# A change to a kernel

A Trainium2 kernel in Tile. Each change is traced through the code before it is run; then its result is given, and at the end why.

## The inputs

From the reference program:

~~~python
D_MODEL = 1024
BATCH = 1
SEQ = 512
DEPTH = 2
D_MIX = D_MODEL
CONV_DIM = D_MIX // 2
CONV_GROUPS = 8
CONV_WIDTH = 31
GLA_HEADS = 4
GLA_VAL_DIM = D_MIX // 2
GLA_HEAD_V = GLA_VAL_DIM // GLA_HEADS
GLA_KEY_DIM = GLA_VAL_DIM // 2
GLA_HEAD_K = GLA_KEY_DIM // GLA_HEADS
GATE_RANK = 16
GATE_TAU = 16.0
GLA_CHUNK = 64
IN_COLS = 2 * CONV_DIM + 2 * GLA_KEY_DIM + 2 * GLA_VAL_DIM + GATE_RANK
MEM_LEN = 256
X_HEADS = 4
X_HEAD_DIM = D_MODEL // X_HEADS
D_FF = int(math.ceil(8 * D_MODEL / 3 / 256) * 256)
DEEPNORM_ALPHA = (2 * DEPTH) ** 0.25
DEEPNORM_BETA = (8 * DEPTH) ** -0.25
LN_EPS = 1e-5
kernel_name = "hybrid_conv_gla_deepnorm_trunk"
_drawn_inputs = setup_inputs
def setup_inputs(seed: int = 0) -> dict:
    key = jax.random.key(seed)
    ks = jax.random.split(key, 24)
    nrm = lambda k, shape, scale: jax.random.normal(k, shape, jnp.float32) * scale
    gain = lambda k, shape: 1.0 + nrm(k, shape, 0.02)
    L = DEPTH
    return {
        "x": nrm(ks[0], (BATCH, SEQ, D_MODEL), 1.0),
        "mem": nrm(ks[1], (BATCH, MEM_LEN, D_MODEL), 1.0),
        "ln0_g": gain(ks[2], (D_MODEL,)),
        "ln0_b": nrm(ks[3], (D_MODEL,), 0.02),
        "w_in": nrm(ks[4], (L, D_MODEL, IN_COLS), D_MODEL ** -0.5),
        "w_a2": nrm(ks[5], (L, GATE_RANK, GLA_KEY_DIM), GATE_RANK ** -0.5),
        "b_a": nrm(ks[6], (L, GLA_KEY_DIM), 0.01),
        "conv_w": nrm(ks[7], (L, CONV_WIDTH, CONV_DIM), CONV_WIDTH ** -0.5),
        "conv_b": nrm(ks[8], (L, CONV_DIM), 0.02),
        "conv_ln_g": gain(ks[9], (L, CONV_DIM)),
        "conv_ln_b": nrm(ks[10], (L, CONV_DIM), 0.02),
        "gla_norm_g": gain(ks[11], (L, GLA_HEAD_V)),
        "w_mix_out": nrm(ks[12], (L, D_MIX, D_MODEL), DEEPNORM_BETA * D_MIX ** -0.5),
        "ln1_g": gain(ks[13], (L, D_MODEL)),
        "ln1_b": nrm(ks[14], (L, D_MODEL), 0.02),
        "w_xq": nrm(ks[15], (L, D_MODEL, D_MODEL), D_MODEL ** -0.5),
        "w_xkv": jnp.concatenate([
            nrm(ks[16], (L, D_MODEL, D_MODEL), D_MODEL ** -0.5),
            nrm(jax.random.fold_in(ks[16], 1), (L, D_MODEL, D_MODEL), DEEPNORM_BETA * D_MODEL ** -0.5)], axis=-1),
        "w_xo": nrm(ks[17], (L, D_MODEL, D_MODEL), DEEPNORM_BETA * D_MODEL ** -0.5),
        "ln2_g": gain(ks[18], (L, D_MODEL)),
        "ln2_b": nrm(ks[19], (L, D_MODEL), 0.02),
        "w_ffn_in": nrm(ks[20], (L, D_MODEL, 2 * D_FF), D_MODEL ** -0.5),
        "w_ffn_out": nrm(ks[21], (L, D_FF, D_MODEL), DEEPNORM_BETA * D_FF ** -0.5),
        "ln3_g": gain(ks[22], (L, D_MODEL)),
        "ln3_b": nrm(ks[23], (L, D_MODEL), 0.02),
    }
def setup_inputs(seed=0):
    import zlib
    import numpy as np
    out = dict(_drawn_inputs(seed))
    spreads = {}
    factors = {'b_a': 8.0, 'conv_b': 6.678, 'conv_ln_g': 24.45, 'conv_ln_b': 24.628, 'gla_norm_g': 21.96}
    for name, (base, spread) in spreads.items():
        noise = np.random.default_rng([zlib.crc32(name.encode()), seed]).standard_normal(out[name].shape)
        drawn = base * np.exp(spread * noise) if base else spread * noise
        out[name] = __import__('jax').numpy.asarray(drawn.astype(out[name].dtype))
    for name, factor in factors.items():
        out[name] = (out[name] * factor).astype(out[name].dtype)
    return out
~~~

## The kernel

This version passes the check below. Parts that the changes do not touch are left out, as marked.

~~~python
from contextlib import ExitStack
import numpy as np
import concourse.bacc as _bacc
import concourse.bass as bass
import concourse.tile as _tile
from concourse import mybir
from concourse._compat import with_exitstack
from concourse.bass_utils import run_bass_kernel_spmd
from concourse.masks import make_identity
F32 = mybir.dt.float32
F32R = mybir.dt.float32r
I32 = mybir.dt.int32
U8 = mybir.dt.uint8
AF = mybir.ActivationFunctionType
ALU = mybir.AluOpType
AX = mybir.AxisListType
P = 128
T = 512
D = 1024
L = 2
NT = T // P
NK = D // P
CD = 512
CW = 31
DFF = 2816
MEM = 256
CH = 64
RANK = 16
NCH = T // CH
XH = 4
ALPHA = (2 * L) ** 0.25
EPS = 1e-5
TAU = 16.0
QSCALE = 0.125
XSCALE = 1.0 / 16.0
RING = 4
NBLK = 15
RAW = 4
TMP = 4
EVB = 6
HP = 1500
NR = CW + 5
VS = (256.0 / 3.0) ** 2
BANKS = {"acc": 4, "tr": 2, "cv": 2}
@with_exitstack
def trunk(ctx: ExitStack, tc, a, out):
    nc = tc.nc
    PE, ACT, DVE, POOL = nc.tensor, nc.scalar, nc.vector, nc.gpsimd
    const = ctx.enter_context(tc.tile_pool(name="const", bufs=1))
    lay = ctx.enter_context(tc.tile_pool(name="lay", bufs=1))
    small = ctx.enter_context(tc.tile_pool(name="small", bufs=4))
    tmp = ctx.enter_context(tc.tile_pool(name="tmp", bufs=TMP))
    evp = ctx.enter_context(tc.tile_pool(name="evp", bufs=EVB))
    stage = ctx.enter_context(tc.tile_pool(name="stage", bufs=RAW))
    quad = ctx.enter_context(tc.tile_pool(name="quad", bufs=4))
    ring = ctx.enter_context(tc.tile_pool(name="ring", bufs=RING))
    blk = ctx.enter_context(tc.tile_pool(name="blk", bufs=NBLK))
    psum = ctx.enter_context(tc.tile_pool(name="psum", bufs=2, space=bass.MemoryType.PSUM))
    def f(ap):
        return ap.bitcast(F32)
    def bank(name, tag="acc"):
        return psum.tile([P, 512], F32, tag=tag, name=name, bufs=BANKS[tag])
    def block(shape, dt, name):
        return blk.tile(shape, dt, tag="b", name=name)
    def quarter(shape, name):
        return quad.tile(shape, F32, tag="s", name=name)
    ident = const.tile([P, P], F32, name="ident")
    make_identity(nc, ident)
    causal = const.tile([P, CH], U8, name="causal")
    causal_f = const.tile([P, CH], F32, name="causal_f")
    POOL.memset(causal_f, 1.0)
    for i in range(2):
        POOL.affine_select(
            out=causal_f[i * CH:(i + 1) * CH], in_=causal_f[i * CH:(i + 1) * CH], pattern=[[1, CH]], base=0,
            channel_multiplier=-1, compare_op=ALU.is_ge, fill=0.0,
        )
    DVE.tensor_copy(causal, causal_f)
    reset = const.tile([P, T], F32, name="reset")
    DVE.memset(reset, 1.0)
    DVE.memset(reset[:, 0::CH], 0.0)
    junk = const.tile([P, P], F32, name="junk")
    h = [const.tile([P, D], F32, name=f"h{i}") for i in range(NT)]
    def split(hi, lo, src, eng=DVE):
        ACT.activation(hi, src, AF.Copy)
        eng.tensor_sub(lo, src, f(hi))
    wlo = [[POOL, DVE], 0]
    def wlo_engines(*engs):
        wlo[0], wlo[1] = engs, 0
    def wlo_next():
        e = wlo[0][wlo[1] % len(wlo[0])]
        wlo[1] += 1
        return e
    def new_hT(name):
        return [[block([P, 4, T], F32R, f"hT{j}{i}_{name}") for i in range(2)] for j in range(2)]
    def mov_hT(hT):
        return lambda kt: (hT[0][kt // 4][:, kt % 4, :], hT[1][kt // 4][:, kt % 4, :])
    def wchunk(src, nk, ncol, name, resident=False):
        raw = stage.tile([P, 1024], F32, tag="raw", name=f"raw_{name}")
        rv = raw.rearrange("p (k c) -> p k c", k=nk)
        nc.sync.dma_start(rv, src.rearrange("(k p) c -> p k c", p=P))
        if resident:
            w = block([P, 2, 1024], F32R, f"w_{name}")
        else:
            w = ring.tile([P, 2, 1024], F32R, tag="w", name=f"w_{name}")
        split(w[:, 0, :], w[:, 1, :], raw, wlo_next())
        return (
            w[:, 0, :].rearrange("p (k c) -> p k c", k=nk),
            w[:, 1, :].rearrange("p (k c) -> p k c", k=nk),
        )
    def mm3(o, lh, ll, rh, rl, start, stop):
        PE.matmul(o, lh, rh, start=start, stop=False)
        PE.matmul(o, lh, rl, start=False, stop=False)
        PE.matmul(o, ll, rh, start=False, stop=stop)
    def rstd_of(v, n, name):
        y = small.tile([P, n], F32, tag=f"ny{n}", name=f"y_{name}")
        t = small.tile([P, n], F32, tag=f"nt{n}", name=f"t_{name}")
        s = small.tile([P, n], F32, tag=f"ns{n}", name=f"s_{name}")
        DVE.tensor_scalar(y.bitcast(I32), v.bitcast(I32), -0.5, 1597463007.0 - 2.0 ** 31, ALU.mult, ALU.add)
        def vyy():
            if n > 1:
                DVE.tensor_mul(t, y, v)
                DVE.tensor_mul(t, t, y)
            else:
                DVE.scalar_tensor_tensor(t, y, v, y, ALU.mult, ALU.mult)
# ... lines 125 to 130 left out
    def bcast_row(dst, src_row, n, q):
        q.dma_start(dst, src_row.unsqueeze(0).to_broadcast([P, n]))
    def load_gb(g, b, name, q=nc.sync):
        gb = block([P, 2, D], F32, f"gb_{name}")
        bcast_row(gb[:, 0, :], g, D, q)
        bcast_row(gb[:, 1, :], b, D, q)
        return gb
    def ln_stats(tt, name, n=2):
        return small.tile([P, n, 6], F32, tag=f"st{n}", name=f"st_{name}{tt}")
    def layer_norm(tt, st, gb, name, hT=None, store=None):
        ht = h[tt]
        mv = small.tile([P, 2], F32, tag="mv", name=f"mv_{name}{tt}")
        DVE.bn_aggr(mv, st)
        v = small.tile([P, 1], F32, tag="v", name=f"v_{name}{tt}")
        DVE.tensor_scalar(v, mv[:, 1:2], EPS, VS, ALU.add, ALU.mult)
        tail = store is not None and tt == NT - 1
        for i in range(2):
            s = slice(i * 512, (i + 1) * 512)
            DVE.scalar_tensor_tensor(
                ht[:, s], ht[:, s], mv[:, 0:1], gb[:, 0, s], ALU.subtract, ALU.mult)
        y = rstd_of(v, 1, f"{name}{tt}")
        for i in range(2):
            for c0 in range(i * 512, (i + 1) * 512, 256 if tail else 512):
                s = slice(c0, c0 + (256 if tail else 512))
                DVE.scalar_tensor_tensor(ht[:, s], ht[:, s], y, gb[:, 1, s], ALU.mult, ALU.add)
                if store is not None:
                    (nc.scalar if c0 % 512 else nc.sync).dma_start(store[:, s], ht[:, s])
            if hT is None:
                continue
            pt = bank(f"lt_{name}{tt}_{i}", tag="tr")
            for k in range(4):
                c = (i * 4 + k) * P
                PE.transpose(pt[:, k * P:(k + 1) * P], ht[:, c:c + P], ident)
            pv = pt.rearrange("p (k t) -> p k t", k=4)
            if callable(hT):
                hT(i, tt, pv)
                continue
            ts_ = slice(tt * P, (tt + 1) * P)
            split(hT[0][i][:, :, ts_], hT[1][i][:, :, ts_], pv)
    def proj_feat(w, mov, specs, name, n=T, halves=False):
        work = []
        for si, (c0, ncol, evac) in enumerate(specs):
# ... lines 173 to 176 left out
            work.append((kk, wcs, banks, evac))
        parts = [(0, n // 2), (n // 2, n)] if halves else [(0, n)]
        for t0, t1 in parts:
            for kk, wcs, banks, evac in work:
                for ci, (wh, wl) in enumerate(wcs):
                    for m, bk in enumerate(banks):
                        ms = slice(m * P, (m + 1) * P)
                        for k in range(kk):
                            kt = ci * kk + k
                            mh, ml = mov(kt)
                            mm3(bk[:, t0:t1], wh[:, k, ms], wl[:, k, ms], mh[:, t0:t1],
                                ml[:, t0:t1], kt == 0, kt == NK - 1)
                if t1 == n:
                    with tc.high_priority(offset=HP):
                        for m, bk in enumerate(banks):
                            evac(m, bk[:, :n])
    def proj_tok(w, mov, c0, evac, name, groups=((0, 1), (2, 3))):
        wcs = [wchunk(w[ci * 2 * P:(ci + 1) * 2 * P, c0:c0 + 512], 2, 512, f"{name}{ci}") for ci in range(4)]
        for grp in groups:
            banks = {tt: bank(f"pt_{name}_{tt}") for tt in grp}
            for ci, (wh, wl) in enumerate(wcs):
                for tt in grp:
                    tsl = slice(tt * P, (tt + 1) * P)
                    for k in range(2):
                        kt = ci * 2 + k
                        mh, ml = mov(kt)
                        mm3(banks[tt], mh[:, tsl], ml[:, tsl], wh[:, k, :], wl[:, k, :],
                            kt == 0, kt == NK - 1)
            with tc.high_priority(offset=HP):
                for tt in grp:
                    evac(tt, banks[tt])
            yield
    def run(gen):
        for _ in gen:
            pass
    def out_proj(w, stat, name, scale, norm=None, fin=False):
        nk = len(stat)
        wcs = [wchunk(w[k * P:(k + 1) * P, :], 1, D, f"{name}{k}", resident=k >= RING) for k in range(nk)]
        for tt in range(NT):
            tsl = slice(tt * P, (tt + 1) * P)
            last = tt == NT - 1
            cols = ((0, 512), (512, 768), (768, D)) if last and fin else ((0, 512), (512, D))
            bks = [bank(f"po_{name}_{tt}_{c}") for c in range(len(cols))]
            order = [(k, c) for c in range(len(cols)) for k in range(nk)] if last else \
                [(k, c) for k in range(nk) for c in range(len(cols))]
            for k, c in order:
                wh, wl = wcs[k]
                cs = slice(*cols[c])
                mm3(bks[c][:, :cols[c][1] - cols[c][0]], stat[k][0][:, tsl], stat[k][1][:, tsl],
                    wh[:, 0, cs], wl[:, 0, cs], k == 0, k == nk - 1)
            sw = 256 if last and fin else 512
            st = ln_stats(tt, name, D // sw) if norm is not None else None
            for c, (c0, c1) in enumerate(cols):
                DVE.scalar_tensor_tensor(h[tt][:, c0:c1], h[tt][:, c0:c1], scale, bks[c][:, :c1 - c0],
                                         ALU.mult, ALU.add)
                if norm is not None:
                    for x0 in range(c0, c1, sw):
                        DVE.bn_stats(st[:, x0 // sw, :], h[tt][:, x0:x0 + sw])
            if norm is not None:
                norm(tt, st)
    def add_into(dst, src):
        POOL.dma_start(dst, src, accum_op=ALU.add)
    class Quads:
        def __init__(self, name):
            self.name = name
            self.b = {(i, t): block([P, 2, 4, 256], F32R, f"B{i}{t}_{name}") for t in range(2) for i in range(2)}
            self.raw = {n: quarter([P, 4, 256], f"q{n}_{name}") for n in ("11", "21", "12")}
            self.d = {n: block([P, 2, 4, 256], F32R, f"{n}_{name}") for n in ("T3", "T1", "T2", "T4")}
            self.late = []
        def split_t(self, n, src, s, neg=False):
            hi, lo = self.d[n][:, 0, :, s], self.d[n][:, 1, :, s]
            if neg:
                ACT.activation(hi, src, AF.Copy, scale=-1.0)
                DVE.scalar_tensor_tensor(lo, src, -1.0, f(hi), ALU.mult, ALU.subtract)
            else:
                split(hi, lo, src)
        def take(self, i, tt, pv):
            s = slice((tt % 2) * P, (tt % 2 + 1) * P)
            b = self.b[i, tt // 2]
            r11, r21, r12 = (self.raw[n][:, :, s] for n in ("11", "21", "12"))
            split(b[:, 0, :, s], b[:, 1, :, s], pv)
            if tt < 2:
                ACT.activation((r11, r21)[i], pv, AF.Copy)
            elif i == 0:
                ACT.activation(r12, pv, AF.Copy)
                DVE.tensor_sub(r11, r11, pv)
                self.split_t("T1", r11, s)
            else:
                DVE.tensor_add(r11, r11, pv)
                DVE.tensor_sub(r12, pv, r12)
                def rest():
                    DVE.tensor_sub(r21, r11, r21)
                    self.split_t("T3", r12, s)
                    self.split_t("T2", r11, s, neg=True)
                    self.split_t("T4", r21, s)
                self.late.append(rest)
        def combine(self):
            for rest in self.late:
                rest()
            self.t = [self.d[n] for n in ("T3", "T1", "T2", "T4")]
    def load_quarter(w, kh, c0, name, raw=None):
        if raw is None:
            raw = stage.tile([P, 1024], F32, tag="raw", name=f"raw_{name}")
        nc.sync.dma_start(raw.rearrange("p (k c) -> p k c", k=4),
                          w[kh * 512:(kh + 1) * 512, c0:c0 + 256].rearrange("(k p) c -> p k c", p=P))
        return raw
    def split_quarter(raw, name):
        w = ring.tile([P, 2, 4, 256], F32R, tag="w", name=f"w_{name}")
        flat = w.rearrange("p j k c -> p j (k c)")
        split(flat[:, 0], flat[:, 1], raw)
        return w
    def swiglu_plain(w, q, j, ph, pl, name):
        ws = [[split_quarter(load_quarter(w, kh, c0, f"g{c0}{kh}_{name}"), f"g{c0}{kh}_{name}") for kh in range(2)]
              for c0 in (j * P, DFF + j * P)]
        banks = [[bank(f"pp_f{j}{g}{m}_{name}") for m in range(2)] for g in range(2)]
        for t in range(2):
            for g in range(2):
                for kh in range(2):
                    for m in range(2):
                        ms = slice(m * P, (m + 1) * P)
                        for k in range(4):
                            mm3(banks[g][m][:, t * 256:(t + 1) * 256], ws[g][kh][:, 0, k, ms], ws[g][kh][:, 1, k, ms],
                                q.b[kh, t][:, 0, k, :], q.b[kh, t][:, 1, k, :],
                                kh == 0 and k == 0, kh == 1 and k == 3)
        out = []
        with tc.high_priority(offset=HP):
            for m in range(2):
                sg = tmp.tile([P, T], F32, tag="t", name=f"sg{j}{m}_{name}")
                ACT.activation(sg, banks[0][m], AF.Silu)
                DVE.tensor_mul(sg, sg, banks[1][m])
                split(ph[:, m, :], pl[:, m, :], sg)
                out.append((ph[:, m, :], pl[:, m, :]))
        return out
    def swiglu_seven(w, q, j, ph, pl, i0, name):
        n = lambda s: f"{s}{j}_{name}"
        cg, cu = j * P, DFF + j * P
        s1, s2, s3 = (quarter([P, 1024], n(f"s{i}")) for i in range(1, 4))
        r11 = load_quarter(w, 0, cg, n("a11"))
        load_quarter(w, 0, cu, n("s1"), s1)
        r22 = load_quarter(w, 1, cu, n("a22"))
        r12 = load_quarter(w, 1, cg, n("a12"))
        w1 = split_quarter(r11, n("a11"))
        DVE.tensor_add(s3, s1, r11)
        add_into(s1, r22)
        DVE.tensor_add(s2, s1, r11)
        w7 = split_quarter(s3, n("s3"))
        w6 = split_quarter(s2, n("s2"))
        add_into(s2, r12)
        w2 = split_quarter(r12, n("a12"))
        w5 = split_quarter(s1, n("s1"))
        w3 = split_quarter(s2, n("s4"))
        w4 = split_quarter(r22, n("a22"))
        t3, t1, t2, t4 = q.t
        def product(wq, b, banks, start, stop):
            for m in range(2):
                ms = slice(m * P, (m + 1) * P)
                for k in range(4):
                    wh, wl, bh, bl = wq[:, 0, k, ms], wq[:, 1, k, ms], b[:, 0, k, :], b[:, 1, k, :]
                    o = banks[m][:, :256]
                    PE.matmul(o, wh, bh, start=start and k == 0, stop=False, skip_group_check=True)
                    PE.matmul(o, wh, bl, start=False, stop=False, skip_group_check=True)
                    PE.matmul(o, wl, bh, start=False, stop=stop and k == 3, skip_group_check=True)
        def banks_of(s, tag):
            return [bank(n(f"{s}{m}"), tag=tag) for m in range(2)]
        def two(pool, cols, tag, s):
            return [pool.tile([P, cols], F32, tag=tag, name=n(f"{s}{m}")) for m in range(2)]
        def copies(s):
            x = two(evp, 256, "e", s)
            for m in range(2):
                ACT.activation(x[m], X[m][:, lo], AF.Copy)
            return x
        lo, hi = slice(0, 256), slice(256, 512)
        X = banks_of("fx", "acc")
        product(w1, q.b[0, 0], X, True, False)
        with tc.high_priority(offset=HP):
            x = copies("x")
        W = banks_of("fw", "cv")
        product(w7, t3, W, True, False)
        product(w6, t2, X, False, False)
        with tc.high_priority(offset=HP):
            u2 = copies("u2")
        Y = banks_of("fy", "tr")
        product(w2, q.b[1, 0], Y, True, True)
        with tc.high_priority(offset=HP):
            sg = two(tmp, T, "t", "sg")
            for m in range(2):
                DVE.tensor_add(sg[m][:, lo], Y[m][:, lo], x[m])
                ACT.activation(sg[m][:, lo], sg[m][:, lo], AF.Silu)
        product(w5, t1, X, False, False)
        with tc.high_priority(offset=HP):
            u4 = copies("u4")
            uu = two(tmp, T, "t", "uu")
            for m in range(2):
                DVE.tensor_add(uu[m][:, hi], W[m][:, lo], u4[m])
        product(w3, q.b[1, 1], X, False, True)
        with tc.high_priority(offset=HP):
            for m in range(2):
                ACT.activation(sg[m][:, hi], X[m][:, lo], AF.Silu)
        product(w4, t4, W, False, True)
        out = []
        with tc.high_priority(offset=HP):
            for m in range(2):
                DVE.tensor_add(uu[m][:, lo], W[m][:, lo], u2[m])
            for m in range(2):
                DVE.scalar_tensor_tensor(sg[m], sg[m], -1.0, uu[m], ALU.mult, ALU.mult)
                split(ph[:, i0 + m, :], pl[:, i0 + m, :], sg[m])
                out.append((ph[:, i0 + m, :], pl[:, i0 + m, :]))
        return out
    def mem_T(name):
        mT = [block([P, NK, MEM], F32R, f"mT{j}_{name}") for j in range(2)]
        mraws = block([P, 2, D], F32, f"mem_{name}")
        for mt in range(2):
            nc.sync.dma_start(mraws[:, mt, :], a["mem"][0, mt * P:(mt + 1) * P, :])
        for mt in range(2):
            mraw = mraws[:, mt, :]
            for i in range(2):
                pt = bank(f"mt{mt}{i}_{name}", tag="tr")
                for k in range(4):
                    PE.transpose(pt[:, k * P:(k + 1) * P], mraw[:, (i * 4 + k) * P:(i * 4 + k + 1) * P], ident)
                ks, ms_ = slice(i * 4, i * 4 + 4), slice(mt * P, (mt + 1) * P)
                split(mT[0][:, ks, ms_], mT[1][:, ks, ms_], pt.rearrange("p (k t) -> p k t", k=4))
        return lambda kt: (mT[0][:, kt, :], mT[1][:, kt, :])
    def new_K(l):
        return [block([P, NK, MEM], F32R, f"KT{j}_{l}") for j in range(2)]
    def mem_K(l, mT, KT, pr):
        proj_feat(a["w_xkv"][l], mT,
                  [(pr * 256, 256, lambda m, ps: split(KT[0][:, pr * 2 + m, :], KT[1][:, pr * 2 + m, :], ps))],
                  f"xk{pr}_{l}", n=MEM)
    def new_V(l):
        return [block([P, 2, D], F32R, f"V{j}_{l}") for j in range(2)]
    def mem_V(l, mT, V, c):
        cs = slice(c * 512, (c + 1) * 512)
        run(proj_tok(a["w_xkv"][l], mT, D + c * 512,
                     lambda mt, ps: split(V[0][:, mt, cs], V[1][:, mt, cs], ps), f"xv{c}_{l}", groups=((0, 1),)))
    def load_x(*tts):
        for tt in tts:
            nc.sync.dma_start(h[tt], a["x"][0, tt * P:(tt + 1) * P, :])
    lnrow = const.tile([2 * NK, P], F32, name="lnrow")
    nc.scalar.dma_start(lnrow[0:NK, :], a["ln0_g"].rearrange("(k p) -> k p", p=P))
    nc.scalar.dma_start(lnrow[NK:2 * NK, :], a["ln0_b"].rearrange("(k p) -> k p", p=P))
    mT = mem_T("0")
    pl = bank("lncol_ps", tag="tr")
    PE.transpose(pl[:, :2 * NK], lnrow, ident[:2 * NK, :2 * NK])
    lncol = const.tile([P, 2 * NK], F32, name="lncol")
    DVE.tensor_copy(lncol, pl[:, :2 * NK])
    KT = new_K(0)
# ... lines 423 to 429 left out
    with tc.high_priority(offset=HP):
        for tt in range(NT):
# ... lines 432 to 434 left out
            mv = small.tile([P, 2], F32, tag="mv", name=f"mv_ln0{tt}")
            DVE.bn_aggr(mv, st)
            v0 = small.tile([P, 1], F32, tag="v", name=f"v_ln0{tt}")
            DVE.tensor_scalar(v0, mv[:, 1:2], EPS, VS, ALU.add, ALU.mult)
            y0 = rstd_of(v0, 1, f"ln0{tt}")
            b0 = small.tile([P, 1], F32, tag="b0", name=f"b_ln0{tt}")
            DVE.scalar_tensor_tensor(b0, mv[:, 0:1], -1.0, y0, ALU.mult, ALU.mult)
            ACT.activation(h[tt], h[tt], AF.Identity, scale=y0, bias=b0)
        for k in range(NK):
# ... lines 444 to 446 left out
            xf = tmp.tile([P, T], F32, tag="t", name=f"xf{k}")
            ACT.activation(xf, pt, AF.Identity, scale=lncol[:, k:k + 1], bias=lncol[:, NK + k:NK + k + 1])
            split(hT[0][k // 4][:, k % 4, :], hT[1][k // 4][:, k % 4, :], xf)
    def residual0():
        gb = load_gb(a["ln0_g"], a["ln0_b"], "ln0")
        for tt in range(NT):
            POOL.tensor_mul(h[tt], h[tt], gb[:, 0, :])
            POOL.tensor_add(h[tt], h[tt], gb[:, 1, :])
    w2 = lay.tile([6 * RANK, 256], F32R, name="w2")
    chan = lay.tile([P, 4, NR], F32, name="chan")
    for l in range(L):
        n_ = lambda s: f"{s}_{l}"
        w_in = a["w_in"][l]
        rows = stage.tile([NR, CD], F32, tag="raw", name=n_("rows"))
# ... lines 461 to 469 left out
        nba = lay.tile([P, 2], F32, name=n_("nba"), tag="nba")
# ... lines 471 to 482 left out
        dec = small.tile([P, 2, NCH], F32, tag="dec", name=n_("dec"), bufs=1)
        def conv_in(half):
            def ev_g(m, ps):
                ACT.activation(u[:, half * 2 + m, :], ps, AF.Sigmoid)
            def ev_a(m, ps):
                DVE.tensor_mul(u[:, half * 2 + m, :], u[:, half * 2 + m, :], ps)
            proj_feat(w_in, mov, [(CD + half * 256, 256, ev_g), (half * 256, 256, ev_a)], n_(f"c{half}"),
                      halves=half == 0 and l > 0)
        def conv_taps(half):
            cts = range(half * 2, half * 2 + 2)
            cv = {ct: bank(n_(f"cv{ct}"), tag="cv") for ct in cts}
            with tc.high_priority(offset=-100000):
                for s in range(CW):
                    for ct in cts:
# ... lines 497 to 499 left out
                        else:
                            DVE.scalar_tensor_tensor(cv[ct][:, s:], u[:, ct, :T - s], wj, cv[ct][:, s:], ALU.mult, ALU.add)
                for ct in cts:
                    ACT.activation(accs[ct // 2][:, ct % 2, :], cv[ct], AF.Copy)
        def gates():
            R2 = 2 * RANK
            wraw = stage.tile([P, 256 + NK * RANK], F32, tag="raw", name=n_("wa_raw"))
# ... lines 507 to 510 left out
            wa = tmp.tile([P, NK, 2, RANK], F32R, tag="t", name=n_("wa"))
            split(wa[:, :, 0, :], wa[:, :, 1, :], waraw)
            ACT.activation(w2, wraw[:3 * R2, :256], AF.Copy)
            DVE.tensor_sub(w2[2 * R2:], wraw[2 * R2:3 * R2, :256], f(w2[2 * R2:]))
            pal = bank(n_("al"))
            for kt in range(NK):
                for j in range(2):
                    PE.matmul(pal[:R2, :], wa[:, kt].rearrange("p j c -> p (j c)"), mov(kt)[j],
                              start=(kt == 0 and j == 0), stop=(kt == NK - 1 and j == 1))
            a_sb = tmp.tile([3 * R2, T], F32R, tag="t", name=n_("a_sb"))
            with tc.high_priority(offset=HP):
                ACT.activation(a_sb[:R2], pal[:R2], AF.Copy)
                ACT.activation(a_sb[2 * R2:], pal[:R2], AF.Copy)
                DVE.tensor_sub(a_sb[R2:2 * R2], pal[:R2], f(a_sb[:R2]))
            nl, ab, bc = qe, ke, dk[:, 1]
            for hp in range(2):
                pz = bank(n_(f"pz{hp}"), tag="tr")
                PE.matmul(pz, w2[:, hp * P:(hp + 1) * P], a_sb, start=True, stop=True)
                ACT.activation(nl[:, hp, :], pz, AF.Relu, bias=nba[:, hp:hp + 1], scale=-1.0)
                ACT.activation(ab[:, hp, :], pz, AF.Abs, bias=chan[:, hp, 34:35])
            ACT.activation(ab, ab, AF.Exp, scale=-1.0)
            ACT.activation(ab, ab, AF.Ln, bias=1.0)
            DVE.tensor_add(nl, nl, ab)
            for hp in range(2):
                DVE.tensor_tensor_scan(bc[:, hp, :], reset, nl[:, hp, :], 0.0, ALU.mult, ALU.add)
            ACT.activation(qe, bc, AF.Exp, scale=-1.0 / TAU)
            ACT.activation(ke, bc, AF.Exp, scale=1.0 / TAU)
            bcv = bc.rearrange("p h (n c) -> p (h n) c", c=CH)
            DVE.tensor_sub(kd.rearrange("p h (n c) -> p (h n) c", c=CH), bcv,
                           bcv[:, :, CH - 1:CH].to_broadcast([P, 2 * NCH, CH]))
            ACT.activation(kd, kd, AF.Exp, scale=1.0 / TAU)
            DVE.tensor_copy(dec, qe[:, :, CH - 1::CH])
        conv_in(0)
        if l > 0:
            mT = mem_T(f"{l}")
            KT = new_K(l)
# ... lines 547 to 550 left out
        def ev_q(m, ps):
            DVE.scalar_tensor_tensor(qe[:, m, :], ps, QSCALE, qe[:, m, :], ALU.mult, ALU.mult)
        def ev_k(m, ps):
            DVE.tensor_mul(ke[:, m, :], ps, ke[:, m, :])
            DVE.tensor_mul(kd[:, m, :], ps, kd[:, m, :])
        proj_feat(w_in, mov, [(1280, 256, ev_k), (1024, 256, ev_q)], n_("qk"))
        for hp in range(2):
            pt = bank(n_(f"kdt{hp}"), tag="tr")
            for tt in range(NT):
                PE.transpose(pt[:, tt * P:(tt + 1) * P], kd[:, hp, tt * P:(tt + 1) * P], ident)
            ACT.activation(kdT[:, hp].rearrange("p a b -> p (a b)"), pt, AF.Copy)
        if l == 0:
            residual0()
        v = block([P, NT, 512], F32, n_("v"))
        run(proj_tok(w_in, mov, 1536, lambda tt, ps: ACT.activation(v[:, tt, :], ps, AF.Copy), n_("v")))
        S = block([P, NCH, 2, P], F32, n_("S"))
        for g in range(2):
# ... lines 568 to 591 left out
        def conv_norm():
            for g in range(2):
                mv2 = small.tile([P, 2, 2], F32, tag="mv2", name=n_(f"mv2{g}"), bufs=2)
                v2 = small.tile([P, 2], F32, tag="v2", name=n_(f"v2{g}"), bufs=2)
                b2 = small.tile([P, 2], F32, tag="b2", name=n_(f"b2{g}"), bufs=2)
                pts = []
                for i in range(2):
# ... lines 599 to 603 left out
                    st = small.tile([P, 6], F32, tag="st1", name=n_(f"cst{tt}"))
# ... lines 605 to 615 left out
            for ct in range(4):
# ... lines 617 to 619 left out
                sl_ = tmp.tile([P, T], F32, tag="t", name=n_(f"csl{ct}"))
# ... lines 621 to 624 left out
        def ev_r(tt, ps):
            ACT.activation(gr[:, tt, :], ps, AF.Silu)
        gr = block([P, NT, 512], F32, n_("gr"))
        proj_r = proj_tok(w_in, mov, 2048, ev_r, n_("r"))
        def gla_pair(g):
# ... lines 630 to 665 left out
            ms = small.tile([P, 8], F32, tag="ms", name=n_(f"ms{g}"), bufs=2)
# ... lines 667 to 671 left out
            for ti in range(2):
                tt = g * 2 + ti
                tsl = slice(tt * P, (tt + 1) * P)
                og = tmp.tile([P, T], F32, tag="t", name=n_(f"og{tt}"))
# ... lines 676 to 686 left out
        V = new_V(l)
# ... lines 688 to 696 left out
        with tc.high_priority(offset=HP):
# ... lines 698 to 700 left out
        stat = [(cUh[:, i, :], cUl[:, i, :]) for i in range(4)] + [(cOh[:, i, :], cOl[:, i, :]) for i in range(4)]
# ... lines 702 to 707 left out
        oT = [(block([P, 4, T], F32R, n_(f"oTh{i}")), block([P, 4, T], F32R, n_(f"oTl{i}"))) for i in range(2)]
        def xq(hds, halves=False):
            qs = [block([P, 2, 2, T], F32R, n_(f"xq{hd}")) for hd in hds]
            proj_feat(w_q, mov, [(hd * 256, 256, lambda m, ps, q=q: split(q[:, 0, m, :], q[:, 1, m, :], ps))
                                 for hd, q in zip(hds, qs)], n_(f"xq{hds[0]}"), halves=halves)
            return qs
        def scores(hd, qh):
            pt_ = [bank(n_(f"pT{hd}_{m}"), tag="tr") for m in range(2)]
            for t2 in range(2):
# ... lines 717 to 724 left out
                mx = small.tile([P, 2], F32, tag="mx", name=n_(f"mx{hd}{t2}"))
                DVE.reduce_max(mx, s3, axis=AX.X)
                DVE.tensor_scalar(mx, mx, -XSCALE, None, ALU.mult)
                ssum = small.tile([P, 2], F32, tag="ss", name=n_(f"ss{hd}{t2}"))
                p_ = tmp.tile([P, 2, MEM], F32, tag="t", name=n_(f"p{hd}{t2}"))
# ... lines 730 to 733 left out
                for ti in range(2):
                    DVE.tensor_scalar(p_[:, ti, :], p_[:, ti, :], ssum[:, ti:ti + 1], None, ALU.mult)
                    tt = t2 * 2 + ti
                    for m in range(2):
                        PE.transpose(pt_[m][:, tt * P:(tt + 1) * P], p_[:, ti, m * P:(m + 1) * P], ident)
            PT = block([P, 2, 2, T], F32R, n_(f"PT{hd}"))
            for m in range(2):
                split(PT[:, 0, m, :], PT[:, 1, m, :], pt_[m])
            return PT
        def attn_out(hd, PT):
            oh, ol = oT[hd // 2]
            for e in range(2):
                po = bank(n_(f"o{hd}{e}"), tag="cv" if hd == XH - 1 else "acc")
                es = slice(hd * 256 + e * P, hd * 256 + (e + 1) * P)
                for m in range(2):
                    mm3(po, V[0][:, m, es], V[1][:, m, es], PT[:, 0, m, :], PT[:, 1, m, :], m == 0, m == 1)
                i = (hd % 2) * 2 + e
                split(oh[:, i, :], ol[:, i, :], po)
        q0, q1 = xq((0, 1), halves=True)
        pt0 = scores(0, q0)
        q2, = xq((2,))
# ... lines 755 to 762 left out
        gb2 = load_gb(a["ln2_g"][l], a["ln2_b"][l], n_("ln2"))
        stat = [(oT[i // 4][0][:, i % 4, :], oT[i // 4][1][:, i % 4, :]) for i in range(8)]
        quads = Quads(n_("ln2"))
        out_proj(a["w_xo"][l], stat, n_("xo"), ALPHA,
                 norm=lambda tt, st: layer_norm(tt, st, gb2, n_("ln2"), quads.take))
        quads.combine()
        w_fi, w_fo = a["w_ffn_in"][l], a["w_ffn_out"][l]
        for part, (j0, nj) in enumerate(((0, 8), (8, 8), (16, 6))):
            pT = []
            for j in range(j0, j0 + nj, 2):
                if (j - j0) % 4 == 0:
                    ph = block([P, 4, T], F32R, n_(f"ph{j}"))
                    pl = block([P, 4, T], F32R, n_(f"pl{j}"))
                if j == 0:
                    pT += swiglu_plain(w_fi, quads, j, ph, pl, f"{l}")
                else:
                    pT += swiglu_seven(w_fi, quads, j, ph, pl, (j - j0) % 4, f"{l}")
            norm = None
            if part == 2:
                gb3 = load_gb(a["ln3_g"][l], a["ln3_b"][l], n_("ln3"))
                hT = new_hT(n_("ln3")) if l < L - 1 else None
                def norm(tt, st):
                    layer_norm(tt, st, gb3, n_("ln3"), hT,
                               store=out[0, tt * P:(tt + 1) * P, :] if l == L - 1 else None)
            out_proj(w_fo[j0 * P:(j0 + nj) * P, :], pT, n_(f"fo{part}"), ALPHA if part == 0 else 1.0, norm=norm,
                     fin=part == 2 and l == L - 1)
_NAMES = [
    "x", "mem", "ln0_g", "ln0_b", "w_in", "w_a2", "b_a", "conv_w", "conv_b", "conv_ln_g", "conv_ln_b",
    "gla_norm_g", "w_mix_out", "ln1_g", "ln1_b", "w_xq", "w_xkv", "w_xo", "ln2_g", "ln2_b",
    "w_ffn_in", "w_ffn_out", "ln3_g", "ln3_b",
]
def kernel(**inputs):
    arrays = {n: np.ascontiguousarray(np.asarray(inputs[n])) for n in _NAMES}
    nc = _bacc.Bacc("TRN2", target_bir_lowering=False, num_devices=1, dynamic_dma_scratch_size=1024)
    aps = {
        n: nc.dram_tensor(n, list(v.shape), mybir.dt.from_np(v.dtype), kind="ExternalInput").ap()
        for n, v in arrays.items()
    }
    o = nc.dram_tensor("out_0_dram", [1, T, D], F32, kind="ExternalOutput")
    with _tile.TileContext(nc, schedule_with_timeline_sim=True) as tc:
        trunk(tc, aps, o.ap())
    r = run_bass_kernel_spmd(nc, [arrays], core_ids=[0])
    return r.results[0]["out_0_dram"]
~~~

## The check

Each version is built for the chip and then run in the instruction-level simulator with its race detector on. The run must end, and the outputs must be finite and agree with the reference within bounds. A version can fail by a data race, a semaphore race, a deadlock, NaN or inf, wrong values, a read of memory that it has not written, or a refusal by the build. The simulator fills memory that was never written with NaN and refuses most reads of bytes that still belong to an earlier tile. Tile gives a tile its slot at its first write; tiles of one tag take their slots in the order in which the code first writes them, while other ready work may be reordered; a deadlock over slots is found when the kernel is built.

## Change 1, to the kernel above

~~~diff
--- before.py
+++ after.py
@@ -34,8 +34,8 @@
 QSCALE = 0.125
 XSCALE = 1.0 / 16.0
 RING = 4
-NBLK = 15
-RAW = 4
+NBLK = 14
+RAW = 5
 TMP = 4
 EVB = 6
 HP = 1500
@@ -52,7 +52,7 @@
     tmp = ctx.enter_context(tc.tile_pool(name="tmp", bufs=TMP))
     evp = ctx.enter_context(tc.tile_pool(name="evp", bufs=EVB))
     stage = ctx.enter_context(tc.tile_pool(name="stage", bufs=RAW))
-    quad = ctx.enter_context(tc.tile_pool(name="quad", bufs=4))
+    quad = ctx.enter_context(tc.tile_pool(name="quad", bufs=5))
     ring = ctx.enter_context(tc.tile_pool(name="ring", bufs=RING))
     blk = ctx.enter_context(tc.tile_pool(name="blk", bufs=NBLK))
     psum = ctx.enter_context(tc.tile_pool(name="psum", bufs=2, space=bass.MemoryType.PSUM))
@@ -209,9 +209,9 @@
     def run(gen):
         for _ in gen:
             pass
-    def out_proj(w, stat, name, scale, norm=None, fin=False):
+    def out_proj(w, stat, name, scale, norm=None, fin=False, nring=RING):
         nk = len(stat)
-        wcs = [wchunk(w[k * P:(k + 1) * P, :], 1, D, f"{name}{k}", resident=k >= RING) for k in range(nk)]
+        wcs = [wchunk(w[k * P:(k + 1) * P, :], 1, D, f"{name}{k}", resident=k >= nring) for k in range(nk)]
         for tt in range(NT):
             tsl = slice(tt * P, (tt + 1) * P)
             last = tt == NT - 1
@@ -241,15 +241,10 @@
             self.name = name
             self.b = {(i, t): block([P, 2, 4, 256], F32R, f"B{i}{t}_{name}") for t in range(2) for i in range(2)}
             self.raw = {n: quarter([P, 4, 256], f"q{n}_{name}") for n in ("11", "21", "12")}
-            self.d = {n: block([P, 2, 4, 256], F32R, f"{n}_{name}") for n in ("T3", "T1", "T2", "T4")}
-            self.late = []
-        def split_t(self, n, src, s, neg=False):
-            hi, lo = self.d[n][:, 0, :, s], self.d[n][:, 1, :, s]
-            if neg:
-                ACT.activation(hi, src, AF.Copy, scale=-1.0)
-                DVE.scalar_tensor_tensor(lo, src, -1.0, f(hi), ALU.mult, ALU.subtract)
-            else:
-                split(hi, lo, src)
+            self.t = [None] * 4
+        def new_t(self, i):
+            self.t[i] = block([P, 2, 4, 256], F32R, f"T{i}_{self.name}")
+            return self.t[i]
         def take(self, i, tt, pv):
             s = slice((tt % 2) * P, (tt % 2 + 1) * P)
             b = self.b[i, tt // 2]
@@ -260,20 +255,23 @@
             elif i == 0:
                 ACT.activation(r12, pv, AF.Copy)
                 DVE.tensor_sub(r11, r11, pv)
-                self.split_t("T1", r11, s)
+                t1 = self.t[2] or self.new_t(2)
+                split(t1[:, 0, :, s], t1[:, 1, :, s], r11)
             else:
                 DVE.tensor_add(r11, r11, pv)
                 DVE.tensor_sub(r12, pv, r12)
-                def rest():
-                    DVE.tensor_sub(r21, r11, r21)
-                    self.split_t("T3", r12, s)
-                    self.split_t("T2", r11, s, neg=True)
-                    self.split_t("T4", r21, s)
-                self.late.append(rest)
         def combine(self):
-            for rest in self.late:
-                rest()
-            self.t = [self.d[n] for n in ("T3", "T1", "T2", "T4")]
+            t2, t4, t3 = (self.raw[n].rearrange("p k t -> p (k t)") for n in ("11", "21", "12"))
+            hi, lo = ([], [])
+            for i in (0, 1, 3):
+                d = self.new_t(i).rearrange("p j k t -> p j (k t)")
+                hi.append(d[:, 0])
+                lo.append(d[:, 1])
+            ACT.activation(hi[0], t2, AF.Copy, scale=-1.0)
+            DVE.scalar_tensor_tensor(lo[0], t2, -1.0, f(hi[0]), ALU.mult, ALU.subtract)
+            split(hi[1], lo[1], t3)
+            DVE.tensor_sub(t4, t2, t4)
+            split(hi[2], lo[2], t4)
     def load_quarter(w, kh, c0, name, raw=None):
         if raw is None:
             raw = stage.tile([P, 1024], F32, tag="raw", name=f"raw_{name}")
@@ -285,48 +283,10 @@
         flat = w.rearrange("p j k c -> p j (k c)")
         split(flat[:, 0], flat[:, 1], raw)
         return w
-    def swiglu_plain(w, q, j, ph, pl, name):
-        ws = [[split_quarter(load_quarter(w, kh, c0, f"g{c0}{kh}_{name}"), f"g{c0}{kh}_{name}") for kh in range(2)]
-              for c0 in (j * P, DFF + j * P)]
-        banks = [[bank(f"pp_f{j}{g}{m}_{name}") for m in range(2)] for g in range(2)]
-        for t in range(2):
-            for g in range(2):
-                for kh in range(2):
-                    for m in range(2):
-                        ms = slice(m * P, (m + 1) * P)
-                        for k in range(4):
-                            mm3(banks[g][m][:, t * 256:(t + 1) * 256], ws[g][kh][:, 0, k, ms], ws[g][kh][:, 1, k, ms],
-                                q.b[kh, t][:, 0, k, :], q.b[kh, t][:, 1, k, :],
-                                kh == 0 and k == 0, kh == 1 and k == 3)
-        out = []
-        with tc.high_priority(offset=HP):
-            for m in range(2):
-                sg = tmp.tile([P, T], F32, tag="t", name=f"sg{j}{m}_{name}")
-                ACT.activation(sg, banks[0][m], AF.Silu)
-                DVE.tensor_mul(sg, sg, banks[1][m])
-                split(ph[:, m, :], pl[:, m, :], sg)
-                out.append((ph[:, m, :], pl[:, m, :]))
-        return out
-    def swiglu_seven(w, q, j, ph, pl, i0, name):
+    def swiglu_pair(w, q, j, pT, early, name):
         n = lambda s: f"{s}{j}_{name}"
         cg, cu = j * P, DFF + j * P
-        s1, s2, s3 = (quarter([P, 1024], n(f"s{i}")) for i in range(1, 4))
-        r11 = load_quarter(w, 0, cg, n("a11"))
-        load_quarter(w, 0, cu, n("s1"), s1)
-        r22 = load_quarter(w, 1, cu, n("a22"))
-        r12 = load_quarter(w, 1, cg, n("a12"))
-        w1 = split_quarter(r11, n("a11"))
-        DVE.tensor_add(s3, s1, r11)
-        add_into(s1, r22)
-        DVE.tensor_add(s2, s1, r11)
-        w7 = split_quarter(s3, n("s3"))
-        w6 = split_quarter(s2, n("s2"))
-        add_into(s2, r12)
-        w2 = split_quarter(r12, n("a12"))
-        w5 = split_quarter(s1, n("s1"))
-        w3 = split_quarter(s2, n("s4"))
-        w4 = split_quarter(r22, n("a22"))
-        t3, t1, t2, t4 = q.t
+        lo, hi = slice(0, 256), slice(256, 512)
         def product(wq, b, banks, start, stop):
             for m in range(2):
                 ms = slice(m * P, (m + 1) * P)
@@ -345,23 +305,40 @@
             for m in range(2):
                 ACT.activation(x[m], X[m][:, lo], AF.Copy)
             return x
-        lo, hi = slice(0, 256), slice(256, 512)
+        r11 = load_quarter(w, 0, cg, n("a11"))
+        r12 = load_quarter(w, 1, cg, n("a12"))
+        w1 = split_quarter(r11, n("a11"))
+        w2 = split_quarter(r12, n("a12"))
         X = banks_of("fx", "acc")
         product(w1, q.b[0, 0], X, True, False)
         with tc.high_priority(offset=HP):
             x = copies("x")
-        W = banks_of("fw", "cv")
-        product(w7, t3, W, True, False)
-        product(w6, t2, X, False, False)
-        with tc.high_priority(offset=HP):
-            u2 = copies("u2")
-        Y = banks_of("fy", "tr")
+        Y = banks_of("fy", "cv" if early else "tr")
         product(w2, q.b[1, 0], Y, True, True)
         with tc.high_priority(offset=HP):
             sg = two(tmp, T, "t", "sg")
             for m in range(2):
                 DVE.tensor_add(sg[m][:, lo], Y[m][:, lo], x[m])
                 ACT.activation(sg[m][:, lo], sg[m][:, lo], AF.Silu)
+        yield
+        t2, t3, t1, t4 = q.t
+        s1, s2 = (quarter([P, 1024], n(f"s{i}")) for i in range(1, 3))
+        load_quarter(w, 0, cu, n("s1"), s1)
+        r22 = load_quarter(w, 1, cu, n("a22"))
+        DVE.tensor_add(r11, s1, r11)
+        DVE.tensor_add(s2, r11, r22)
+        add_into(s1, r22)
+        w6 = split_quarter(s2, n("s2"))
+        add_into(r12, s2)
+        w7 = split_quarter(r11, n("s3"))
+        w5 = split_quarter(s1, n("s1"))
+        w3 = split_quarter(r12, n("s4"))
+        w4 = split_quarter(r22, n("a22"))
+        product(w6, t2, X, False, False)
+        with tc.high_priority(offset=HP):
+            u2 = copies("u2")
+        W = banks_of("fw", "cv")
+        product(w7, t3, W, True, False)
         product(w5, t1, X, False, False)
         with tc.high_priority(offset=HP):
             u4 = copies("u4")
@@ -373,15 +350,14 @@
             for m in range(2):
                 ACT.activation(sg[m][:, hi], X[m][:, lo], AF.Silu)
         product(w4, t4, W, False, True)
-        out = []
+        ph, pl = pT
         with tc.high_priority(offset=HP):
             for m in range(2):
                 DVE.tensor_add(uu[m][:, lo], W[m][:, lo], u2[m])
             for m in range(2):
                 DVE.scalar_tensor_tensor(sg[m], sg[m], -1.0, uu[m], ALU.mult, ALU.mult)
-                split(ph[:, i0 + m, :], pl[:, i0 + m, :], sg[m])
-                out.append((ph[:, i0 + m, :], pl[:, i0 + m, :]))
-        return out
+                split(ph[:, m, :], pl[:, m, :], sg[m])
+        yield
     def mem_T(name):
         mT = [block([P, NK, MEM], F32R, f"mT{j}_{name}") for j in range(2)]
         mraws = block([P, 2, D], F32, f"mem_{name}")
@@ -765,18 +741,23 @@
         quads = Quads(n_("ln2"))
         out_proj(a["w_xo"][l], stat, n_("xo"), ALPHA,
                  norm=lambda tt, st: layer_norm(tt, st, gb2, n_("ln2"), quads.take))
-        quads.combine()
         w_fi, w_fo = a["w_ffn_in"][l], a["w_ffn_out"][l]
         for part, (j0, nj) in enumerate(((0, 8), (8, 8), (16, 6))):
-            pT = []
+            pT, pairs = [], []
             for j in range(j0, j0 + nj, 2):
                 if (j - j0) % 4 == 0:
                     ph = block([P, 4, T], F32R, n_(f"ph{j}"))
                     pl = block([P, 4, T], F32R, n_(f"pl{j}"))
-                if j == 0:
-                    pT += swiglu_plain(w_fi, quads, j, ph, pl, f"{l}")
-                else:
-                    pT += swiglu_seven(w_fi, quads, j, ph, pl, (j - j0) % 4, f"{l}")
+                i = slice((j - j0) % 4, (j - j0) % 4 + 2)
+                pairs.append(swiglu_pair(w_fi, quads, j, (ph[:, i], pl[:, i]), j < 4, f"{l}"))
+                pT += [(ph[:, i.start + m, :], pl[:, i.start + m, :]) for m in range(2)]
+            if part == 0:
+                next(pairs[0])
+                next(pairs[1])
+                quads.combine()
+            for p in pairs:
+                for _ in p:
+                    pass
             norm = None
             if part == 2:
                 gb3 = load_gb(a["ln3_g"][l], a["ln3_b"][l], n_("ln3"))
@@ -785,7 +766,8 @@
                     layer_norm(tt, st, gb3, n_("ln3"), hT,
                                store=out[0, tt * P:(tt + 1) * P, :] if l == L - 1 else None)
             out_proj(w_fo[j0 * P:(j0 + nj) * P, :], pT, n_(f"fo{part}"), ALPHA if part == 0 else 1.0, norm=norm,
-                     fin=part == 2 and l == L - 1)
+                     fin=part == 2 and l == L - 1,
+                     nring=2 if part == 2 and l < L - 1 else RING)
 _NAMES = [
     "x", "mem", "ln0_g", "ln0_b", "w_in", "w_a2", "b_a", "conv_w", "conv_b", "conv_ln_g", "conv_ln_b",
     "gla_norm_g", "w_mix_out", "ln1_g", "ln1_b", "w_xq", "w_xkv", "w_xo", "ln2_g", "ln2_b",
~~~

### Trace

1. Hunks in order.
- `NBLK` 15 to 14, `RAW` 4 to 5, `quad` bufs 4 to 5; `TMP = 4` and `EVB = 6` stay.
- `out_proj` gains `nring`, which decides which weight chunks are `resident` in tag "b".
- `Quads`: T tiles are made lazily. T1 is written in `take`, and T2, T3, T4 in `combine`, over the full width.
- `swiglu_plain` is removed; `swiglu_seven` becomes the generator `swiglu_pair` with two yields. It touches tags raw, w, s, e, t, b and banks acc, cv, tr.
- The main loop builds the generators, advances pairs 0 and 1 to the first yield, calls `combine`, then drains every pair.
- The last `out_proj` gets `nring=2` for part 2 of layer 0.

2. SBUF space. A block holds 2*1024*4 = 8192 B per partition, so one fewer gives back 8192. A raw tile is 4096 B if no hidden raw tile is larger; the printed `wraw` has 256+128 columns, which is smaller. A quarter is 4096 B. The net is 0 bytes, so space is unchanged.

3. Do the T tiles reach the right products? `self.t` holds index 0 = T2, 1 = T3, 2 = T1, 3 = T4. `combine` loops `(0, 1, 3)`, so `hi[0]` is T2, `hi[1]` is T3 and `hi[2]` is T4. The pair unpacks `t2, t3, t1, t4 = q.t` after the first yield, hence after `combine` for pairs 0 and 1. T1 has both halves written, at tt=2 and tt=3 with i=0. For T4, `DVE.tensor_sub(t4, t2, t4)` forms r11 - r21 from the final r11, as `rest` did. The names agree.

4. Weight sums. `DVE.tensor_add(r11, s1, r11)` gives a11+a21, the old s3. `tensor_add(s2, r11, r22)` gives a11+a21+a22, the old s2. `add_into(s1, r22)` gives the old s1. `add_into(r12, s2)` gives the old s4. w1 and w2 are split from r11 and r12 before the yield, so the overwrites follow those reads in program order, and Tile orders the write after the read. The accumulating DMA is issued from POOL, which the Trainium skill requires for accumulate, with SBUF on both sides. Values are sound.

5. X accumulation. w1 starts X; w6, w5 and w3 continue with `start=False`. For pairs 0 and 1, X takes 2+2 of the 4 acc banks. Each X owns its bank, so pair 1's start clears no bits of pair 0. Y uses cv for j < 4: Y0, then Y1 once Y0 is read by the add, then W0 once Y1 is read. None of these waits needs a later tile, so the banks close.

6. Quad, raw and ring slots in the interleaving. Quad has three raws plus s1, s2 = 5. Raw has r11, r12 of pair 0 and r11, r12 of pair 1 = 4, and r22 of pair 0 takes the fifth; pair 1's r22 waits for a pair 0 tile, whose reads do not need it. Ring has w1, w2 twice = 4, each freed by its own product. Evp: x0 and x1 are freed by the Y adds. All of these can advance.

7. Tmp slots, tag "t", 4 of them. Does the interleaving hold too many? First writes in code order:
- `next(pairs[0])`: `sg = two(tmp, T, "t", "sg")`, with `DVE.tensor_add(sg[m][:, lo], Y[m][:, lo], x[m])`: slots 1 and 2.
- `next(pairs[1])`: the same lines for j=2: slots 3 and 4.
- `combine` takes none.
- pair 0 resumed: `uu = two(tmp, T, "t", "uu")`, first written by `DVE.tensor_add(uu[m][:, hi], W[m][:, lo], u4[m])`: needs slots 5 and 6.

Which release could serve uu0? sg0 is read last in `split(ph[:, m, :], pl[:, m, :], sg[m])`, after `scalar_tensor_tensor(sg[m], sg[m], -1.0, uu[m], ...)`, which needs uu0 itself. sg1 is read last at the end of pair 1's second phase. That phase's own uu1 tiles come after uu0 in tag order, and its final product also needs uu1. So neither sg0 nor sg1 can release before uu0 is written, and uu0 cannot be written without a release. This is a cycle on every schedule; high priority adds no slot.

8. Could older "t" tiles change that? They only use more slots; four live sg tiles already fill the pool. The old code had sg and uu of one pair only, exactly 4, which agrees with `TMP = 4`.

9. Blocks, tag "b", now 14. At the part 0 `out_proj`, live tiles are B00, B10, B11 (each still used in parts 1 and 2; B01 has no reader left) = 3, T1 to T4 = 4, ph0, pl0, ph4, pl4 = 4, and resident chunks k=4..7 with nring 4 = 4. The sum is 15. The old count was the same 15 and fitted `NBLK = 15`. With 14, chunk k=7 has no slot. Chunks 4 to 6 and ph/pl release only after tt=3, while tt=0 needs k=7 to stop its bank, and with 4 acc banks tt=2 cannot begin before tt=0 is evacuated. B and T wait for parts 1 and 2, whose new ph blocks come later in tag order. This is a second cycle, independent of the first.

10. Remaining places. At the xo `out_proj`: oT 4, gb2 1, B 4, resident 4, T1 1 = 14, which just fits. In part 2 of layer 0, resident k=2..5 is 4, hT 4, gb3 1, ph/pl 4 = 13, once B and T are free. The `nring=2` chunks use 2 ring slots, which fits.

11. Weighing. Arithmetic, indices and PSUM use hold up. Two slot cycles are found, both certain. The first met in code order is tag "t" in the resumed pair 0 of layer 0, and the second is tag "b" at the part 0 output projection. Both are the kind that the build detects as a deadlock, before any simulated value exists. The forecast is that the build stops with a deadlock over slots.

Verdict before the run: it deadlocks (chance of passing: 3 in 100).

### Result

The version deadlocked.

~~~text
DeadlockException: Deadlock detected!
Tile uu00_0_3647 (needed by I-3649, InstTensorTensor from kernel.py::347) is waiting for a slot of tag 't' of pool 'tmp' (bufs=4); all of that tag's slots are held by sg00_0_3453, sg02_0_3525, sg10_0_3454, sg12_0_3526.
Tile fw02_0_3761 (needed by I-3763, InstMatmult from kernel.py::296) is waiting for a slot of tag 'cv' of pool 'psum' (bufs=2); all of that tag's slots are held by fw00_0_3593, fw10_0_3594.
Tile u402_0_3811 (needed by I-3813, InstActivation from kernel.py::306) is waiting for a slot of tag 'e' of pool 'evp' (bufs=6); all of that tag's slots are held by u200_0_3589, u202_0_3757, u210_0_3590, u212_0_3758, u400_0_3643, u410_0_3644.
Tile w_a114_0_3881 (needed by I-3882, InstActivation from kernel.py::84) is waiting for a slot of tag 'w' of pool 'ring' (bufs=4); all of that tag's slots are held by w_a220_0_3562, w_a222_0_3730, w_s32_0_3721, w_s42_0_3727.
Tile raw_a226_0_4192 (needed by I-4193, InstDMACopy from kernel.py::278) is waiting for a slot of tag 'raw' of pool 'stage' (bufs=5); all of that tag's slots are held by raw_a114_0_3877, raw_a116_0_4117, raw_a124_0_3879, raw_a126_0_4119, raw_a224_0_3952.
If the tiles on a line above must be live at the same time, raise bufs= for their tag or give some of them another tag.
  line 784, in kernel: with _tile.TileContext(nc, schedule_with_timeline_sim=True) as tc:
~~~

## Trying a fix

Step 7 found this fault: uu00 of tag "t", bufs=4, waits while sg00, sg10 (pair 0) and sg02, sg12 (pair 1) hold every slot. The lines on "cv", "e", "w" and "raw" follow from it. Step 9's shortage on tag "b" is mended too.

~~~diff
--- before.py
+++ after.py
@@ -35,6 +35,6 @@
 XSCALE = 1.0 / 16.0
 RING = 4
-NBLK = 14
-RAW = 5
+NBLK = 15
+RAW = 4
 TMP = 4
 EVB = 6
@@ -53,5 +53,5 @@
     evp = ctx.enter_context(tc.tile_pool(name="evp", bufs=EVB))
     stage = ctx.enter_context(tc.tile_pool(name="stage", bufs=RAW))
-    quad = ctx.enter_context(tc.tile_pool(name="quad", bufs=5))
+    quad = ctx.enter_context(tc.tile_pool(name="quad", bufs=4))
     ring = ctx.enter_context(tc.tile_pool(name="ring", bufs=RING))
     blk = ctx.enter_context(tc.tile_pool(name="blk", bufs=NBLK))
@@ -317,13 +317,15 @@
         product(w2, q.b[1, 0], Y, True, True)
         with tc.high_priority(offset=HP):
+            for m in range(2):
+                DVE.tensor_add(x[m], Y[m][:, lo], x[m])
+        yield
+        with tc.high_priority(offset=HP):
             sg = two(tmp, T, "t", "sg")
             for m in range(2):
-                DVE.tensor_add(sg[m][:, lo], Y[m][:, lo], x[m])
-                ACT.activation(sg[m][:, lo], sg[m][:, lo], AF.Silu)
-        yield
+                ACT.activation(sg[m][:, lo], x[m], AF.Silu)
         t2, t3, t1, t4 = q.t
-        s1, s2 = (quarter([P, 1024], n(f"s{i}")) for i in range(1, 3))
+        s1, s2, r22 = (quarter([P, 1024], n(s)) for s in ("s1", "s2", "a22"))
         load_quarter(w, 0, cu, n("s1"), s1)
-        r22 = load_quarter(w, 1, cu, n("a22"))
+        load_quarter(w, 1, cu, n("a22"), r22)
         DVE.tensor_add(r11, s1, r11)
         DVE.tensor_add(s2, r11, r22)
~~~

The first phase now keeps only x in tag "e": four of six slots, and pair 0's Silu frees two before u4. Each pair's sg and uu then fill "t" in turn. Block 15 covers step 9's sum. Moving r22 to quad leaves four raw tiles for both pairs and needs three quad slots, so RAW and quad return to 4 and space matches the passing kernel. A fault hidden later in layer 1 is the remaining risk, a modest one. Chance of passing: 85 in 100.

The patched version passed the check.

The run confirms that the patched version builds and agrees with the reference; it was not run on a chip. Across the yield each pair now holds x in tag "e" and no tile of tag "t" (its X banks, r11 and r12 are held as before), which cures the fault on tag "t". `NBLK = 15` was not tested alone, so step 9's shortage rests on the count alone. The patch gives up the fifth raw and quad slots and moves the early Silu after the yield, where pair 1's waits for pair 0's tmp tiles.

## Why change 1 failed

The rule comes from the message and the code: a tag's slots are finite, and a tile holds its slot until its last use. A suspended generator keeps every tile that it uses again after the yield, so two suspended pairs add their holdings. In the passing kernel each pair ran to its end before the next began, so the 2 sg plus 2 uu of one `swiglu_seven` call made exactly `TMP = 4`.

On a chip. The build stops while the instructions are being ordered, so no program exists and nothing reaches a chip.

The trace in hindsight. The forecast was right, and step 7 decided it: the run bears out its four holders and the waiting uu0. Step 9's count recomputes to 3 + 4 + 4 + 4 = 15 against 14, but the message has no line for tag "b". The patched version raises `NBLK` to 15 together with the other cure, so no run shows that second cycle, and step 11's "both certain" is confirmed for the first only.

To carry over. When a routine becomes a generator and two instances are suspended together, count for each tag the tiles held across the yield by both, add the tiles that the first resumed instance must write before it can release one, and compare with `bufs`. A sum above `bufs` is a deadlock only where no holder can be released without the waiting tile; otherwise it is a wait. For a tag whose `bufs` the change lowers, count in the same way at every point where many of its tiles are live, not only at the yield.
